# A change to a kernel

A Trainium2 kernel in raw Bass. Each change is traced through the code before it is run; then its result is given, and at the end why.

## The inputs

From the reference program:

~~~python
D_MODEL = 1024
BATCH = 1
SEQ = 256
DEPTH = 2
DEC_BATCH = 8
DEC_SEQ = 16
PAST_LEN = 512
CHUNK = 64
N_A = max(1, DEPTH // 2)
N_B = DEPTH - N_A
EPS = 1e-6
D_FF = 2816
PLE_DIM = 256
SSM_EXPAND = 2
D_INNER = SSM_EXPAND * D_MODEL
SSM_HEAD_DIM = 64
SSM_HEADS = D_INNER // SSM_HEAD_DIM
SSM_GROUPS = 4
SSM_HPG = SSM_HEADS // SSM_GROUPS
D_STATE = 128
CONV_W = 4
GN = SSM_GROUPS * D_STATE
CONV_DIM = D_INNER + 2 * GN
IN_A = D_INNER + CONV_DIM + SSM_HEADS
SSD_CHUNK = CHUNK
MLA_HEADS = 16
Q_LORA = 512
KV_LORA = 256
QK_NOPE = 64
QK_ROPE = 32
V_HEAD = 64
ROPE_BASE = 10000.0
ATTN_SCALE = (QK_NOPE + QK_ROPE) ** -0.5
Q_BLOCK = 128
kernel_name = 'yoco_ssd_mla_macaron_stream_step'
~~~

The reference program's inputs, by name, type and shape:

~~~text
x_prompt: float32 [1, 256, 1024]
x_sample: float32 [8, 16, 1024]
p_prompt: float32 [2, 1, 256, 256]
p_sample: float32 [2, 8, 16, 256]
state_conv: float32 [1, 8, 3, 3072]
state_ssm: float32 [1, 8, 32, 64, 128]
cache_kv_latent: float32 [8, 512, 256]
cache_k_rope: float32 [8, 512, 32]
ln_ffn1: float32 [2, 1024]
w1_gate: float32 [2, 1024, 2816]
w1_up: float32 [2, 1024, 2816]
w1_down: float32 [2, 2816, 1024]
ln_mix: float32 [2, 1024]
ln_ffn2: float32 [2, 1024]
w2_gate: float32 [2, 1024, 2816]
w2_up: float32 [2, 1024, 2816]
w2_down: float32 [2, 2816, 1024]
ln_ple: float32 [2, 1024]
w_ple_in: float32 [2, 256, 1024]
w_ple_gate: float32 [2, 1024, 1024]
a_in_proj: float32 [1, 1024, 5152]
a_conv_w: float32 [1, 4, 3072]
a_conv_b: float32 [1, 3072]
a_dt_bias: float32 [1, 32]
a_A_log: float32 [1, 32]
a_D: float32 [1, 32]
a_norm: float32 [1, 2048]
a_out_proj: float32 [1, 2048, 1024]
ln_kv: float32 [1024]
w_kv_a: float32 [1024, 288]
kv_norm: float32 [256]
kr_norm: float32 [32]
w_kv_b: float32 [256, 2048]
k_norm: float32 [64]
b_w_dq: float32 [1, 1024, 512]
b_q_norm: float32 [1, 512]
b_w_q_b: float32 [1, 512, 1536]
b_qn_nope: float32 [1, 64]
b_qn_rope: float32 [1, 32]
b_w_o: float32 [1, 1024, 1024]
~~~

## The kernel

This version passes the check below. Parts that the changes do not touch are left out, as marked.

~~~python
import concourse.bass as bass
from concourse import mybir
from contextlib import ExitStack
import numpy as np
F32 = mybir.dt.float32
F32R = mybir.dt.float32r
ALU = mybir.AluOpType
ACT = mybir.ActivationFunctionType
AX = mybir.AxisListType
P = 128
D_MODEL = 1024
SEQ, STREAMS, STEPS = 256, 8, 16
TOK = SEQ + STREAMS * STEPS
TT = TOK // P
# ... lines 15 to 19 left out
HEADS, HD, GROUPS, N = 32, 64, 4, 128
# ... lines 21 to 24 left out
PAST = 512
KEYS = PAST + STEPS
MH, NOPE, ROPE, VH = 16, 64, 32, 64
QD = NOPE + ROPE
# ... lines 29 to 31 left out
SLOTS = 4
# ... lines 33 to 57 left out
def build(nc, T):
    ctx = ExitStack()
    with ctx:
# ... lines 61 to 71 left out
        ident = sb("ident", [P, P])
        ones = sb("ones", [P, P])
        std = sb("std", [P, TOK])
        rstd = sb("rstd", [P, 2, TOK])
# ... lines 76 to 79 left out
        bank = [pair[i // 2][:, i % 2, :] for i in range(8)]
# ... lines 81 to 88 left out
        with ExitStack() as ssd:
# ... lines 90 to 96 left out
            facc = sb("facc", [P, KD, TOK], F32, ssd)
            zs = sb("zs", [P, 4, TOK], F32, ssd)
            xsT = sb("xsT", [P, 4, TOK], F32, ssd)
            BC = sb("BC", [P, 2, TOK], F32, ssd)
# ... lines 101 to 124 left out
            S = sb("S", [P, STREAMS, 512], F32, ssd)
# ... lines 126 to 137 left out
        with ExitStack() as mla:
# ... lines 139 to 150 left out
            cTh = sb("cTh", [P, 2, 2, KEYS], F32R, mla)
            ckv = sb("ckv", [P, TT, KV_LORA], F32, mla)
            cT = sb("cT", [P, 2, TOK], F32, mla)
# ... lines 154 to 158 left out
            with ExitStack() as split:
                cTb = sb("cTb", [P, 2, 2, KEYS], F32, split)
            cTl = sb("cTl", [P, 2, 2, KEYS], F32R, mla)
# ... lines 162 to 173 left out
        craw = lowA[:, 2560:3584].rearrange("p (k t) -> p k t", k=2)
# ... lines 175 to 185 left out
        rsT = std
        rsT2 = sqt
        ksq = sqacc[:, :, :].rearrange("p a t -> p (a t)")[:, 0:STREAMS * 4 * MH].rearrange(
# ... lines 189 to 203 left out
        blk = sem("blk")
# ... lines 205 to 207 left out
        filled = sem("filled")
# ... lines 209 to 226 left out
        conv_done = sem("conv_done")
# ... lines 228 to 237 left out
        bt_ps = sem("bt_ps")
        y_rstd = sem("y_rstd")
        xw_ready = sem("xw_ready")
        bm_ready = sem("bm_ready")
        g_ps = sem("g_ps")
# ... lines 243 to 262 left out
        f_evac = sem("f_evac")
# ... lines 264 to 283 left out
        past_hi = sem("past_hi")
        past_lo = sem("past_lo")
# ... lines 286 to 288 left out
        past_std = sem("past_std")
        past_rstd = sem("past_rstd")
# ... lines 291 to 296 left out
        rs_turn_ps = sem("rs_turn_ps")
        rs_ev = sem("rs_ev")
        rs_st = sem("rs_st")
# ... lines 300 to 335 left out
        c_ld = [sem(f"c_ld{i}") for i in range(2)]
        rope_ld = sem("rope_ld")
        cn_ld = [sem(f"cn_ld{i}") for i in range(2)]
        sc_ps = sem("sc_ps")
# ... lines 340 to 350 left out
        EX_BANK = (0, 1, 4, 5)
# ... lines 352 to 354 left out
        CRED = SLOTS
        IN_BANK = (6, 7, 1, 2, 6, 7, 6, 7, 6, 7)
        def in_block(g, b):
            return MIX + 1 + MIX_ORDER.index(("in", g, b))
        def out_block(g, b):
            return MIX + 1 + MIX_ORDER.index(("out", g, b))
# ... lines 361 to 371 left out
        def f_pair(g, b):
            return pair[b % 2 if g == GROUPS - 1 or (g == GROUPS - 2 and b >= 2) else 2][:, :, 0:TOK]
# ... lines 374 to 376 left out
        def tiles(t, w=P):
            return slice(t * w, (t + 1) * w)
        def bc(ap, shape, axis):
            return ap.unsqueeze(axis).broadcast_to(shape)
# ... lines 381 to 383 left out
        def rs_past(b0, b1, at, n):
            return bass.AP(rs_rows.tensor, b0 * MH * KEYS + at, [[KEYS, MH * (b1 - b0)], [1, n]])
# ... lines 386 to 440 left out
        def _(pool):
            c = [KD]
            def step(ins):
                c[0] += 1
                ins.then_inc(sq_step, 1)
                pool.wait_ge(sq_step, c[0])
# ... lines 447 to 522 left out
            for e in range(4 * TT):
# ... lines 524 to 531 left out
                pool.tensor_tensor(qr[:, :, H2:ROPE], qr[:, :, H2:ROPE], xs_[:, :, 0:H2], ALU.add).then_inc(q_rows_ready, 1)
# ... lines 533 to 535 left out
            pool.dma_start(kr_rows, krT[NOPE:QD, SEQ:TOK]).then_inc(rope_ld, 16)
            pool.memset(Pb[:, :, KEYS:640], 0.0).then_inc(filled, 1)
            for b in range(STREAMS):
                if b >= 2:
                    pool.wait_ge(past_ps, 8 * (b - 1))
                pool.dma_start(cTb[:, b % 2, :, 0:PAST], T["cacheT"][b]).then_inc(c_ld[b % 2], 16)
                if b == 2:
                    pool.wait_ge(rs_ev, 1)
                    pool.dma_start(bass.AP(rs_rows.tensor, PAST, [[KEYS, MH], [MH * KEYS, STREAMS], [1, STEPS]]),
                                   rsT2[0:MH, P:2 * P]).then_inc(rs_st, 16)
                elif b == 3:
                    pool.wait_ge(stack_hi, 2)
                    for x in (xh, xl):
                        for r in range(2):
                            pool.dma_start(x[ROPE * r:ROPE * r + ROPE, :, SEQ:TOK], x[NOPE:QD, :, SEQ:TOK]).then_inc(rope_ld, 16)
# ... lines 551 to 553 left out
            def past_keys(b):
                if b < 2:
                    pool.wait_ge(past_ps, 8 * (STREAMS - 1 + b))
                    pool.dma_start(cTb[:, b, :, 0:PAST], T["cacheT"][b]).then_inc(c_ld[b], 16)
                else:
                    pool.wait_ge(qc_ps, 8)
                    pool.wait_ge(past_lo, STREAMS + b)
                    pool.dma_start(craw, T["cacheT"][b]).then_inc(c_ld[b % 2], 16)
            def past_rope(b):
# ... lines 563 to 566 left out
                pool.dma_start(kraw[:, 0:PAST], T["krcT"][b]).then_inc(rope_ld, 16)
                pool.dma_start(kraw[:, PAST:KEYS], kr_spread(b)).then_inc(rope_ld, 16)
            past_keys(0)
            past_rope(0)
            pool.wait_ge(rs_ev, 2)
            pool.dma_start(rs_past(0, 6, 0, 3 * P), rsT[0:6 * MH, :]).then_inc(rs_st, 16)
            pool.dma_start(rs_past(0, 6, 3 * P, P), rsT2[0:6 * MH, 0:P]).then_inc(rs_st, 16)
            past_keys(1)
# ... lines 575 to 586 stand in the diff
            pool.dma_start(praw, T["p"][1]).then_inc(p_ld, 16)
            squares(7)
            for k in range(KD):
# ... lines 590 to 593 left out
        def _(act):
            A = nc.scalar.activation
            c = [0]
            def step(ins):
                c[0] += 1
                ins.then_inc(act_chain, 1)
                act.wait_ge(act_chain, c[0])
            def hi_split(n, i=0):
# ... lines 602 to 605 left out
                act.wait_ge(blk, i * SLOTS + (n + 1))
                w = WIDTH[n]
                A(whi[:, r, 0:w], raw[:, r, 0:w], ACT.Copy).then_inc(hi_ready, 1)
# ... lines 609 to 612 left out
            def x_hi(m, k):
                act.wait_ge(h_new, 8 * m + k + 1)
                A(xh[:, k, :], h[:, k, :], ACT.Copy, scale=gains[:, m, k:k + 1]).then_inc(xh_ready, 1)
            def gate_up(u, m=None):
                base = BASE[f"gu{u}"]
                def pair(i, n0, last=False):
                    for j in range(2):
# ... lines 620 to 622 left out
                        A(tg[:, j, :], tg[:, j, :], ACT.Silu).then_inc(sg_ready, 1)
# ... lines 624 to 626 left out
                        A(ah[:, i * 2 + (n0 // 2 + j), :], tu[:, j, :], ACT.Copy).then_inc(ah_ready, 1)
# ... lines 628 to 634 left out
            def down(u, m):
                for j in range(KD):
                    if u % 2 and j == KD - 2:
                        act.wait_ge(p_ld, 16 * (4 + u // 2))
                        A(phi[:, :, :], praw, ACT.Copy).then_inc(ph_ready, 1)
# ... lines 640 to 642 left out
            def kx_hi(k):
                act.wait_ge(h_new, 32 + k + 1)
                A(kxh[:, k, :], h[:, k, :], ACT.Copy, scale=gains[:, NORMS, k:k + 1]).then_inc(kxh_ready, 1)
            def ple_act(l, m):
                for i in range(2):
                    n = BASE[f"pi{l}"] + i
                    hi_split(n + 3)
                    act.wait_ge(blk, CRED + n + 1)
                    if i:
                        norm_std(m)
                    for jj in range(4):
                        A(pin[:, 4 * i + jj, :], bank[PIN_BANK[4 * i + jj]][:, 0:TOK], ACT.Copy).then_inc(pin_ready, 1)
# ... lines 655 to 661 left out
            for r in range(AHEAD):
                act.wait_ge(raw_loaded[r], 16)
                A(whi[:, r, 0:WIDTH[r]], raw[:, r, 0:WIDTH[r]], ACT.Copy).then_inc(hi_ready, 1)
# ... lines 665 to 676 left out
            def silu(g, b):
                s = b % 2
                act.wait_ge(conv_ready, 6 * g + b + 1)
                dst = xsT[:, b, :] if b < 4 else BC[:, b - 4, :]
                A(dst[:, 0:SEQ], cy[:, s, 0:SEQ], ACT.Silu)
                A(dst[:, SEQ:TOK].rearrange("p (s t) -> p s t", t=STEPS), samp(cy[:, s, :])[:, :, 0:STEPS],
                  ACT.Silu).then_inc(conv_done, 1)
            def in_proj(g, b):
# ... lines 685 to 690 stand in the diff
                    act.wait_ge(in_evac, 10 * g + b + 1)
                    A(cy[:, s, 0:CW], xp[:, s, 0:CW], ACT.Identity, bias=cw[:, ch, CONV_W:CONV_W + 1],
                      scale=cw[:, ch, 0:1]).then_inc(c0_ready, 1)
# ... lines 694 to 699 stand in the diff
                hi_split(out_block(g, b) + 3)
            def dt_exps():
                act.preload_act_table(ACT.Exp)
                act.wait_ge(dt_dve, 1)
                A(dts[:, 1, :], dts[:, 1, :], ACT.Exp)
                step(A(dv[1], dv[0], ACT.Abs))
                A(dv[2], dv[1], ACT.Exp, scale=-1.0).then_inc(dt_act, 1)
                act.preload_act_table(ACT.Ln)
# ... lines 708 to 716 stand in the diff
                A(dec[:, 0:STREAMS, :], bank[5][:, 0:STREAMS * HEADS].rearrange("p (s h) -> p s h", h=HEADS), ACT.Exp)
                A(dec[:, STREAMS, :], bank[0][:, 128:160], ACT.Exp).then_inc(da_ready, 1)
            def seg_diff(g, t):
# ... lines 720 to 724 left out
            def seg_exp(g, t):
                A(seg[:, t, :], seg[:, t, :], ACT.Exp, scale=-1.0).then_inc(decay_ready, 1)
            def z_gate(g, i):
                act.wait_ge(in_evac, 10 * g + 7 + i)
                A(zs[:, i, :], zs[:, i, :], ACT.Silu).then_inc(z_done, 1)
            def y_split(g, i):
                act.wait_ge(y_ready, 4 * g + i + 1)
                A(y_hi(g, i), zs[:, i, :], ACT.Copy, scale=ang[:, 4 * g + i:4 * g + i + 1]).then_inc(yh_ready, 1)
# ... lines 733 to 735 left out
            def x_square(k):
                A(facc[:, k, :], h[:, k, :], ACT.Square).then_inc(sq_step, 1)
            for g in range(GROUPS):
# ... lines 739 to 754 left out
                    seg_diff(g, 0)
                in_proj(g, 4)
                if g:
# ... lines 758 to 766 stand in the diff
                elif not last:
                    seg_diff(g, 2)
                    out_proj(g - 1, 3)
# ... lines 770 to 808 left out
            A(rstd[:, 0, :], bank[5][:, 0:TOK], ACT.Copy).then_inc(y_std, 1)
# ... lines 810 to 870 left out
            def q_evac(e):
                cg, t = divmod(e, TT)
                act.wait_ge(q_turn_ps, e + 1)
                src = bank[6 + e % 2][0:QD, :].rearrange("p (h t) -> p h t", h=4)
# ... lines 875 to 924 left out
            def key_weights(k):
                A(wkh[:, k, :], wk[:, k, :], ACT.Copy).then_inc(wk_hi, 1)
            def value_evac(v):
                act.wait_ge(vp_ps, v + 1)
                A(Vp[:, v // 2, 512 * (v % 2):512 * (v % 2) + 512], bank[6 + v % 2][:, :], ACT.Copy).then_inc(vp_ev, 1)
            def past_split(b):
                act.wait_ge(c_ld[b % 2], 16 * (b // 2 + 1))
                A(cTh[:, b % 2, :, 0:PAST], cTb[:, b % 2, :, 0:PAST], ACT.Copy).then_inc(past_hi, 1)
# ... lines 933 to 950 left out
            def p_turned(x):
                act.wait_ge(pt_ps, x + 1)
                A(PT[:, x % 2, :], bank[2 if x % 2 else 6][:, 0:384], ACT.Copy).then_inc(pt_ev, 1)
            act.preload_act_table(ACT.Exp)
# ... lines 955 to 960 stand in the diff
                for i in range(3):
                    past_square(8 * y + i)
                p_turned(2 * y)
                p_turned(2 * y + 1)
                if y == 0:
                    A(rsT2[0:MH, P:2 * P], bank[2][0:MH, 384:512], ACT.Copy).then_inc(rs_ev, 1)
# ... lines 967 to 972 left out
                else:
                    act.wait_ge(rs_turn_ps, 2)
                    A(rsT[0:6 * MH, :], bank[2][0:6 * MH, 0:3 * P], ACT.Copy)
                    A(rsT2[0:6 * MH, 0:P], bank[2][0:6 * MH, 3 * P:4 * P], ACT.Copy).then_inc(rs_ev, 1)
                past_square(8 * y + 5)
                act.wait_ge(po_ps, 2 * y + 2)
# ... lines 979 to 984 stand in the diff
                    act.wait_ge(q_kept, 12)
                    A(z[NOPE:QD, :, SEQ:TOK], Qs[NOPE:QD, 4 * y - 4:4 * y, :, :].rearrange("p b h q -> p (b h q)").rearrange(
                        "p (k c) -> p k c", k=KD), ACT.Copy).then_inc(stack_hi, 1)
                past_square(8 * y + 7)
# ... lines 989 to 1006 stand in the diff
                    ins = A(QCh[:, k, :, 2 * j:2 * j + 2, :],
                            bank[QC_BANK[j % 4]][:, tiles(k, 2 * P)].rearrange("p (h b q) -> p b h q", h=2, b=STREAMS), ACT.Copy)
                ins.then_inc(qc_hi, 1)
                if j == 5:
                    act.preload_act_table(ACT.Exp)
            def s_exp(u):
                s, o = u % 2, 64 + 8 * (u % 2)
                act.wait_ge(s_max_ready, u + 1)
                A(Pb[:, s, 0:KEYS], Pb[:, s, 0:KEYS], ACT.Exp, bias=sm[:, o + 2:o + 3], scale=SCALE,
                  accum_out=sm[:, o + 4:o + 5]).then_inc(s_exp_ready, 1)
            def s_turned(u):
# ... lines 1018 to 1021 left out
                A(PTs[:, b % 2, 0:4, tiles(g)], bank[6].rearrange("p (k q) -> p k q", k=4), ACT.Copy)
                A(PTs[:, b % 2, 4, tiles(g)], bank[0][:, 0:P], ACT.Copy).then_inc(pt_ev, 1)
            def s_latent(n):
                b, k = divmod(n, 2)
                act.wait_ge(po_ps, MH + n + 1)
                A(OL[:, k, b, :, :], bank[1 if k else 7][:, 0:256].rearrange("p (h q) -> p h q", h=MH),
# ... lines 1028 to 1037 stand in the diff
                if u >= 2:
                    s_latent(u - 2)
# ... lines 1040 to 1045 stand in the diff
            for n in range(UNITS - 2, UNITS):
                s_latent(n)
            for i in range(4):
                act.wait_ge(s_head_ps, i + 1)
                A(xh[:, 2 * i:2 * i + 2, SEQ:TOK], bank[HEAD_BANK[i]][:, 0:2 * P].rearrange("p (y q) -> p y q", y=2),
                  ACT.Copy).then_inc(oh_ready, 1)
# ... lines 1052 to 1056 left out
            act.wait_ge(blk, CRED + WO + 8)
# ... lines 1058 to 1063 left out
        def _(dve):
            V = nc.vector
            c = [0]
            def step(ins):
                c[0] += 1
                ins.then_inc(dve_chain, 1)
                dve.wait_ge(dve_chain, c[0])
            def lo_split(n, i=0):
# ... lines 1072 to 1075 left out
                V.tensor_tensor(wlo[:, r, 0:w], raw[:, r, 0:w], whi[:, r, 0:w].bitcast(F32),
                                ALU.subtract).then_inc(lo_ready, 1)
            def norm_rstd(m):
                dve.wait_ge(std_ready, m + (m < 5))
                V.reciprocal(rstd[:, m % 2, :], std[:, :]).then_inc(rstd_ready, 1)
                dve.wait_ge(rstd_ready, m + (m < 5))
            def x_lo(m, k):
                dve.wait_ge(xh_ready, 8 * m + k + 1)
                V.scalar_tensor_tensor(out=xl[:, k, :], in0=h[:, k, :], scalar=gains[:, m, k:k + 1],
                                       in1=xh[:, k, :].bitcast(F32), op0=ALU.mult, op1=ALU.subtract).then_inc(xl_ready, 1)
            def gate_up(u, m, norm_sums=None, behind=None):
                base, r = BASE[f"gu{u}"], rstd[:, m % 2, :]
                def pair(i, n0, last=False):
                    for j in range(2):
                        n, fs = base + n0 + 2 * j, KF * u + n0 // 2 + j
                        dve.wait_ge(blk, i * SLOTS + (CRED + n + 2))
# ... lines 1092 to 1172 left out
            def evac(g, b):
                n, s = in_block(g, b), b % 2
                dve.wait_ge(blk, CRED + n + 1)
                src = bank[IN_BANK[b]]
# ... lines 1177 to 1201 left out
            def dt_step(i):
                if i == 0:
                    V.tensor_tensor(dt_heads, bank[4][0:HEADS, 0:TOK], r[0:HEADS, :], ALU.mult).then_inc(dt_ready, 1)
                if i == 1:
                    dve.wait_ge(dtT_ps, 1)
                    V.tensor_tensor(dv[0], bank[5][:, 0:96].rearrange("p (t h) -> p t h", t=TT),
                                    bc(dts[:, 0, :], (P, TT, HEADS), 1), ALU.add).then_inc(dt_dve, 1)
                if i == 2:
                    dve.wait_ge(dt_act, 1)
                    V.tensor_scalar(dv[3], dv[2], 1.0, None, ALU.add).then_inc(dt_dve, 1)
# ... lines 1212 to 1216 left out
                if i == 3:
# ... lines 1218 to 1221 left out
                    step(V.scalar_tensor_tensor(out=aR[:, :, :], in0=dtR[:, :, :], scalar=-1.0,
                                                in1=bc(dts[:, 1, :], (P, TT, HEADS), 1), op0=ALU.mult, op1=ALU.mult))
                    V.tensor_tensor(am, bc(aR[:, 2, :], (P, STREAMS, HEADS), 1), bc(ind[:, :], (P, STREAMS, HEADS), 2),
                                    ALU.mult).then_inc(dtR_ready, 1)
                if i == 6:
                    dve.wait_ge(dtT_ps, 2)
                    step(V.tensor_copy(acs[:, :, :], bank[0][:, 0:96].rearrange("p (t h) -> p t h", t=TT)))
                    V.tensor_tensor(toend[:, :, :], bank[0][:, 96:192].rearrange("p (t h) -> p t h", t=TT), acs[:, :, :],
                                    ALU.subtract).then_inc(acs_ready, 1)
            def b_rows(g):
                dve.wait_ge(bt_ps, g + 1)
                step(V.tensor_copy(Brow[:, :, :], bank[3][:, 0:TOK].rearrange("p (t n) -> p t n", t=TT)))
                V.tensor_tensor(Bm[:, :, :], bc(Brow[:, 2, :], (P, 2, P), 1), bc(par[:, :], (P, 2, P), 2), ALU.mult)
                dve.wait_ge(filled, 3)
                V.tensor_copy(bass.AP(Cm, 0, [[STREAMS * 32, P], [64, STREAMS // 2], [32 + STEPS, 2], [1, STEPS]]),
                              BC[:, 1, SEQ:TOK].rearrange("p (j e t) -> p j e t", e=2, t=STEPS)).then_inc(bm_ready, 1)
            def x_rows(g, t):
                hd, hs = (P, HPG, HD), slice(HPG * g, HPG * g + HPG)
                dve.wait_ge(xt_ps, 3 * g + t + 1)
                v3 = xdt[:, t, :].rearrange("p (h d) -> p h d", h=HPG)
                step(V.tensor_tensor(v3, bank[t][:, :].rearrange("p (h d) -> p h d", h=HPG), bc(dtR[:, t, hs], hd, 2),
                                     ALU.mult))
                V.tensor_tensor(xw[:, t, :].rearrange("p (h d) -> p h d", h=HPG), v3, bc(toend[:, t, hs], hd, 2),
                                ALU.mult).then_inc(xw_ready, 1)
            def g_mask(g):
                dve.wait_ge(g_ps, g + 1)
                V.tensor_tensor(Gm[:, :], bank[5][:, 0:TOK], mask[:, :, :].rearrange("p t l -> p (t l)"),
                                ALU.mult).then_inc(gm_ready, 1)
            def decay_cb(g, t):
# ... lines 1251 to 1253 left out
                V.tensor_tensor(v, v, bc(Gm[:, tiles(t)], (P, HPG, P), 1), ALU.mult).then_inc(decay_cb_ready, 1)
            def y_old(g, k):
# ... lines 1256 to 1259 left out
                V.tensor_tensor(yoff[:, k, :].rearrange("p (h d) -> p h d", h=HPG),
                                bank[3 if k else 4][:, :].rearrange("p (h d) -> p h d", h=HPG),
                                bc(eacs[:, k + 1, HPG * g:HPG * g + HPG], (P, HPG, HD), 2), ALU.mult).then_inc(yo_ready, 1)
# ... lines 1263 to 1267 left out
            def state_second(g):
# ... lines 1269 to 1271 left out
                V.tensor_tensor(S1[:, :], S1[:, :], bank[5][:, :], ALU.add).then_inc(s1_ready, 1)
            def state_add(g, r):
                dve.wait_ge(state_ps, 4 * g + 3 + r // 2)
                for i in (2 * r, 2 * r + 1):
                    b = SORDER[i]
                    dve.wait_ge(s_dec, 8 * g + i + 1)
                    V.tensor_tensor(S[:, b, :], S[:, b, :], state_bank(g, i)[:, :], ALU.add).then_inc(state_ready, 1)
            def y_rows(g):
                dve.wait_ge(y_tile_ps, 3 * g + 3)
                for i in range(5):
                    if i < 4:
                        dve.wait_ge(z_done, 4 * g + i + 1)
                        V.scalar_tensor_tensor(out=xsT[:, i, :], in0=xsT[:, i, :], scalar=dcol[:, 4 * g + i:4 * g + i + 1],
                                               in1=bank[i][:, 0:TOK], op0=ALU.mult, op1=ALU.add).then_inc(y_evac, 1)
                        dve.wait_ge(y_evac, 4 * g + i + 1)
                        V.tensor_tensor(zs[:, i, :], zs[:, i, :], xsT[:, i, :], ALU.mult).then_inc(y_ready, 1)
                    if i:
                        dve.wait_ge(yh_ready, 4 * g + i)
                        V.scalar_tensor_tensor(out=y_lo(g, i - 1), in0=zs[:, i - 1, :],
                                               scalar=ang[:, 4 * g + i - 1:4 * g + i], in1=y_hi(g, i - 1).bitcast(F32),
                                               op0=ALU.mult, op1=ALU.subtract).then_inc(yl_ready, 1)
            def f_add(g, b):
                two = slice(2 * b, 2 * b + 2)
                dve.wait_ge(blk, CRED + out_block(g, b) + 1)
                if g == 0:
                    V.tensor_copy(facc[:, two, :], f_pair(g, b)).then_inc(f_evac, 2)
                else:
                    V.tensor_tensor(facc[:, two, :], facc[:, two, :], f_pair(g, b), ALU.add).then_inc(f_evac, 2)
            def y_square_sum(g):
                for i in range(4):
                    dve.wait_ge(y_sq, 4 * g + i + 1)
                    if g or i > 1:
                        dve.wait_ge(sq_step, y_summed(g) + i - 4)
                        V.tensor_tensor(sqacc[:, 0, :], sqacc[:, 0, :], zs[:, i, :], ALU.add).then_inc(sq_step, 1)
                    elif i == 1:
                        V.tensor_tensor(sqacc[:, 0, :], zs[:, 0, :], zs[:, 1, :], ALU.add).then_inc(sq_step, 1)
# ... lines 1308 to 1319 stand in the diff
            conv(0, 0)
            evac(0, 1)
            dt_step(1)
# ... lines 1323 to 1379 left out
            step(V.reciprocal(rows[:, 0, :], rows[:, 0, :]))
            V.tensor_tensor(std[:, :].rearrange("p (t l) -> p t l", t=TT), bc(ident[:, :], (P, TT, P), 1),
                            bc(rows[:, 0, :], (P, TT, P), 2), ALU.mult).then_inc(y_rstd, 1)
            lo_split(n + 3)
            f_add(GROUPS - 1, 0)
            dve.wait_ge(y_std, 2)
            for b in range(2):
                residual(b)
# ... lines 1388 to 1393 stand in the diff
                x_lo(2, k)
            lo_split(n + 6)
            def norm_square_sum():
                dve.wait_ge(sq_step, y_summed(GROUPS - 1) + 2)
                step(V.tensor_tensor(sqacc[:, 0, :], facc[:, 0, :], facc[:, 1, :], ALU.add))
                for k in range(2, KD):
# ... lines 1400 to 1402 left out
                    ins = V.tensor_tensor(sqacc[:, 0, :], sqacc[:, 0, :], facc[:, k, :], ALU.add)
# ... lines 1404 to 1418 left out
            def token_rows(x):
                dve.wait_ge(row_std, x + 1)
                V.reciprocal(rows[:, x, :], rows[:, x, :]).then_inc(rows_ready, 1)
                dve.wait_ge(rows_ready, x + 1)
            token_rows(0)
            dve.wait_ge(blk, CRED + KV + 3)
# ... lines 1425 to 1468 left out
            for cg in range(4):
# ... lines 1470 to 1472 left out
                for t in range(TT):
# ... lines 1474 to 1485 left out
                    src = bank[3 * (cg % 2) + t][:, 0:384].rearrange("p (h d) -> p h d", h=4)
# ... lines 1487 to 1497 left out
            for w in range(ITEMS):
# ... lines 1499 to 1502 left out
                if w >= 4:
                    V.reciprocal(rsn[:, 8 * (w - 4):8 * (w - 4) + 8], sm[:, o + 8:o + 16]).then_inc(key_rows_ready, 1)
# ... lines 1505 to 1510 left out
                src = bank[EX_BANK[w % 4]][:, :].rearrange("p (h d) -> p h d", h=8)
                kv_ = kn[:, w % 2, :].rearrange("p (h d) -> p h d", h=8)
                V.tensor_copy(kv_[:, :, NOPE:QD], bc(krow[:, w // 2, NOPE:QD], (P, 8, ROPE), 1))
                V.tensor_tensor(kv_[:, :, 0:NOPE], src, bc(sm[:, o + 16:o + 24], (P, 8, NOPE), 2), ALU.mult).then_inc(key_rows_ready, 1)
            def key_weights(k):
                dve.wait_ge(wk_hi, k + 1)
                V.tensor_tensor(wkl[:, k, :], wk[:, k, :], wkh[:, k, :].bitcast(F32), ALU.subtract).then_inc(wk_lo, 1)
            def past_split(b):
                dve.wait_ge(past_hi, b + 1)
                V.tensor_tensor(cTl[:, b % 2, :, 0:PAST], cTb[:, b % 2, :, 0:PAST], cTh[:, b % 2, :, 0:PAST].bitcast(F32),
                                ALU.subtract).then_inc(past_lo, 1)
# ... lines 1522 to 1526 left out
            def p_max(x):
# ... lines 1528 to 1531 left out
                V.tensor_tensor(Pb[:, s, 0:384], bank[4 + s][:, 0:384], mk, ALU.add).then_inc(p_masked, 1)
# ... lines 1533 to 1540 left out
            def p_norm(x):
                s, o = x % 2, 48 + 8 * (x % 2)
                dve.wait_ge(p_exp_ready, x + 1)
                step(V.reciprocal(sm[:, o + 6:o + 8], sm[:, o + 4:o + 6]))
                V.tensor_scalar(Pb[:, s, 0:128], Pb[:, s, 0:128], sm[:, o + 6:o + 7], None, ALU.mult)
                V.tensor_scalar(Pb[:, s, 128:384], Pb[:, s, 128:384], sm[:, o + 7:o + 8], None, ALU.mult).then_inc(p_ready, 1)
            p_max(0)
            p_max(1)
# ... lines 1549 to 1554 stand in the diff
                for i in range(8):
                    past_sums(8 * y + i)
                    if i == 2 and more:
# ... lines 1558 to 1560 left out
                    if i == 5:
                        if more:
                            p_norm(2 * y + 2)
                        dve.wait_ge(oh_ready, y + 1)
                        V.tensor_tensor(xl[:, y, 0:SEQ], bank[7 if y % 2 else 3][:, 0:SEQ], xh[:, y, 0:SEQ].bitcast(F32),
# ... lines 1566 to 1571 stand in the diff
                        z, b0 = ((xh, 0), (xl, 4))[y - 3]
                        dve.wait_ge(rope_ld, 80)
                        V.tensor_tensor(z[NOPE:QD, :, SEQ:TOK],
                                        Qs[NOPE:QD, b0:b0 + 4, :, :].rearrange("p b h q -> p (b h q)").rearrange(
                                            "p (k c) -> p k c", k=KD), z[NOPE:QD, :, SEQ:TOK].bitcast(F32),
                                        ALU.subtract).then_inc(stack_lo, 1)
# ... lines 1578 to 1595 stand in the diff
                    ins = V.tensor_tensor(QCl[:, k, :, 2 * j:2 * j + 2, :],
                                          bank[QC_BANK[j % 4]][:, tiles(k, 2 * P)].rearrange("p (h b q) -> p b h q", h=2, b=STREAMS),
                                          QCh[:, k, :, 2 * j:2 * j + 2, :].bitcast(F32), ALU.subtract)
# ... lines 1599 to 1601 left out
            def s_max(u):
                s, o = u % 2, 64 + 8 * (u % 2)
                p, r = (t[:, s, 0:KEYS].rearrange("p (a t) -> p a t", a=2) for t in (Pb, kn))
                dve.wait_ge(pt_ps, MH + max(u - 1, 0))
                dve.wait_ge(rk_ld[s], 16 * (u // 2 + 1))
                dve.wait_ge(sc_ps, u + 1)
                step(V.tensor_tensor(p, pair[1][:, :, 0:KEYS // 2], r, ALU.mult))
                V.tensor_tensor(p, p, pair[2][:, :, 0:KEYS // 2], ALU.add).then_inc(s_added, 1)
                dve.wait_ge(s_added, u + 1)
                step(V.reduce_max(sm[:, o:o + 1], Pb[:, s, 0:KEYS], axis=AX.X))
                V.tensor_scalar(sm[:, o + 2:o + 3], sm[:, o:o + 1], -SCALE, None, ALU.mult).then_inc(s_max_ready, 1)
# ... lines 1613 to 1620 stand in the diff
                step(V.reciprocal(sm[:, o + 5:o + 6], sm[:, o + 4:o + 5]))
# ... lines 1622 to 1629 stand in the diff
                lo_split(WO + b)
            for i in range(4):
                two = slice(2 * i, 2 * i + 2)
                dve.wait_ge(oh_ready, MH // 2 + i + 1)
                V.tensor_tensor(xl[:, two, SEQ:TOK], bank[HEAD_BANK[i]][:, 0:2 * P].rearrange("p (y q) -> p y q", y=2),
                                xh[:, two, SEQ:TOK].bitcast(F32), ALU.subtract).then_inc(ol_ready, 1)
            for b in range(6):
                lo_split(WO + b + 3)
                dve.wait_ge(blk, CRED + WO + b + 1)
                V.tensor_tensor(h[:, b, :], h[:, b, :], bank[2 + b % 4][:, 0:TOK], ALU.add).then_inc(h_new, 1)
# ... lines 1640 to 1642 left out
            for b in (6, 7):
                dve.wait_ge(blk, CRED + WO + b + 1)
                V.tensor_tensor(h[:, b, :], h[:, b, :], bank[2 + b % 4][:, 0:TOK], ALU.add).then_inc(h_new, 1)
# ... lines 1646 to 1652 left out
        def _(pe):
            M = nc.tensor.matmul
# ... lines 1655 to 1667 left out
            def norm_sum(m):
                pe.wait_ge(sq_done, m + 1)
                M(bank[NORM_BANK[m]][:, 0:TOK], ones[:, :], sqacc[:, m % 2, :], start=True, stop=True).then_inc(ms_ready, 1)
# ... lines 1671 to 1743 left out
            ins.then_inc(blk, 1)
            norm_sum(1)
            def in_proj(g, b):
# ... lines 1747 to 1754 left out
                product(bank[IN_BANK[b]][:, 0:TOK], n % SLOTS, 0, KD, *X, True, True).then_inc(blk, 1)
            def out_proj(g, b):
                n = out_block(g, b)
                weights(n)
                for x in range(2):
# ... lines 1760 to 1764 left out
                    else:
                        pe.wait_ge(f_evac, 8 * g + j - (3 if g == GROUPS - 1 else 1))
# ... lines 1767 to 1771 left out
                ins.then_inc(blk, 1)
# ... lines 1773 to 1778 left out
            def decay_sums():
                pe.wait_ge(dtR_ready, 1)
                for t in range(TT):
                    M(bank[0][:, 32 * t:32 * t + 32], mask[:, t, :], aR[:, t, :], start=True, stop=True)
                    M(bank[0][:, 96 + 32 * t:128 + 32 * t], ones[:, :] if t < 2 else same[:, :], aR[:, t, :],
                      start=True, stop=True)
                for t in range(TT):
                    M(bank[4][0:HEADS, tiles(t)], aR[:, t, :], mask[:, t, :], start=True, stop=True)
# ... lines 1787 to 1810 stand in the diff
                pe.wait_ge(s_ld, 16 * (g + 1))
                pe.wait_ge(bm_ready, g + 1)
                for e in range(2):
                    for j in range(4):
                        b = 2 * j + e
                        ins = M(bank[3][32 * j:32 * j + 32, :], Cm[:, b, :], S[:, b, :], start=e == 0, stop=e == 1)
# ... lines 1817 to 1819 left out
                M(bank[5][:, :], Brow[:, 1, :], xw[:, 1, :], start=True, stop=True).then_inc(state_ps, 1)
            def old_state(g):
                pe.wait_ge(s1_ready, 2 * g + 1)
                M(bank[4][:, :], BC[:, 1, tiles(1)], S1[:, :], start=True, stop=True).then_inc(y_old_ps, 1)
# ... lines 1824 to 2091 left out
            def s_scores(u):
                b, g = divmod(u, 2)
                s = b % 2
                if g == 0:
                    pe.wait_ge(past_lo, STREAMS + b + 1)
# ... lines 2097 to 2109 left out
                ins.then_inc(sc_ps, 1)
# ... lines 2111 to 2125 left out
            pe.wait_ge(rs_ev, 2)
# ... lines 2127 to 2130 left out
            absorb(7)
            for u in range(UNITS):
                if u == 0:
# ... lines 2134 to 2140 stand in the diff
                    pe.wait_ge(rs_ev, 3)
                if u >= 2:
                    s_values(u - 2)
                pe.wait_ge(p_ready, MH + u + 1)
                pe.wait_ge(pt_ev, MH + u)
                for j in range(5):
                    ins = nc.tensor.transpose(bank[6][:, tiles(j)] if j < 4 else bank[0][:, 0:P], Pb[:, u % 2, tiles(j)], ident[:, :])
# ... lines 2148 to 2158 left out
            for b in range(6):
# ... lines 2160 to 2166 left out
                ins.then_inc(blk, 1)
# ... lines 2168 to 2170 left out
            for k in range(KD):
                for b in (6, 7):
                    ins = product(bank[2 + b % 4][:, 0:TOK], (WO + b) % SLOTS, k, k + 1, *X, k == 0, k == KD - 1)
                    if b == 6 and k == KD - 1:
                        ins.then_inc(blk, 1)
                if k < KD - 1:
                    ins.then_inc(wo_ps, 1)
            ins.then_inc(blk, 1)
# ... lines 2179 to 2187 left out
    A = {k: np.asarray(v) for k, v in inp.items()}
# ... lines 2189 to 2296 left out
~~~

## The check

Each version is built for the chip and then run in the instruction-level simulator with its race detector on. The run must end, and the outputs must be finite and agree with the reference within bounds. A version can fail by a data race, a semaphore race, a deadlock, NaN or inf, wrong values, a read of memory that it has not written, or a refusal by the build. The simulator fills memory that was never written with NaN and refuses most reads of bytes that still belong to an earlier tile.

## Change 1, to the kernel above

~~~diff
--- before.py
+++ after.py
@@ -575,12 +575,13 @@
             pool.wait_ge(p_masked, MH)
             pool.memset(vnew, 0.0).then_inc(filled, 1)
             past_rope(1)
-            pool.wait_ge(rs_ev, 3)
-            pool.dma_start(rs_past(6, 8, 0, 3 * P), rsT[0:2 * MH, :]).then_inc(rs_st, 16)
-            pool.dma_start(rs_past(6, 8, 3 * P, P), rsT2[0:2 * MH, 0:P]).then_inc(rs_st, 16)
             for b in range(2, STREAMS):
                 past_keys(b)
                 past_rope(b)
+                if b == 2:
+                    pool.wait_ge(rs_ev, 3)
+                    pool.dma_start(rs_past(6, 8, 0, 3 * P), rsT[0:2 * MH, :]).then_inc(rs_st, 16)
+                    pool.dma_start(rs_past(6, 8, 3 * P, P), rsT2[0:2 * MH, 0:P]).then_inc(rs_st, 16)
             pool.wait_ge(cn_ld[1], 32 * 4)
             pool.wait_ge(cn_ld[1], 16 * 4)
             squares(6)
@@ -685,6 +686,9 @@
                 s = b % 2
                 if g or b:
                     hi_split(in_block(g, b) + 3)
+                if b == 5 and g == 0:
+                    act.preload_act_table(ACT.Exp)
+                    decay_rows()
                 if b < 6:
                     ch = channels(g, b)
                     step(A(samp(xp[:, s, :])[:, :, 0:3], cstate[:, ch, :].rearrange("p (s t) -> p s t", t=3), ACT.Copy))
@@ -694,6 +698,9 @@
                     A(cout[:, ch, 0:3], xp[:, s, SEQ:SEQ + 3], ACT.Copy)
                     A(cout[:, ch, 3:27].rearrange("p (s t) -> p s t", t=3), samp(xp[:, s, :])[:, :, STEPS:STEPS + 3],
                       ACT.Copy).then_inc(cout_ready, 1)
+                if b == 5 and g == 0:
+                    decay_exps()
+                    act.preload_act_table(ACT.Silu)
                 if 1 <= b <= 6 and (g or 1 < b < 6):
                     silu(g, b - 1)
             def out_proj(g, b):
@@ -708,9 +715,10 @@
             def dt_log():
                 act.wait_ge(dt_dve, 2)
                 A(dv[6], dv[3], ACT.Ln).then_inc(dt_act, 1)
-            def decay_exps():
+            def decay_rows():
                 act.wait_ge(dtT_ps, 2)
                 A(acsT[:, :], bank[4][0:HEADS, 0:TOK], ACT.Copy)
+            def decay_exps():
                 act.wait_ge(acs_ready, 1)
                 A(toend[:], toend[:], ACT.Exp)
                 A(eacs[:], acs[:], ACT.Exp)
@@ -758,9 +766,6 @@
                     seg_diff(g, 1)
                 if g and not last:
                     out_proj(g - 1, 2)
-                if g == 0:
-                    decay_exps()
-                    act.preload_act_table(ACT.Silu)
                 in_proj(g, 5)
                 if g == 0:
                     silu(0, 5)
@@ -955,6 +960,13 @@
             value_evac(2)
             p_exp(0)
             p_exp(1)
+            def keys_split(b):
+                s = b % 2
+                act.wait_ge(c_ld[s], 16 * (STREAMS // 2 + b // 2 + 1))
+                if b >= 2:
+                    act.wait_ge(sc_ps, 2 * b - 2)
+                A(cTh[:, s, :, 0:PAST], craw if b >= 2 else cTb[:, s, :, 0:PAST], ACT.Copy)
+                A(cTh[:, s, :, PAST:KEYS], cT[:, :, SEQ + STEPS * b:SEQ + STEPS * b + STEPS], ACT.Copy).then_inc(past_hi, 1)
             value_evac(3)
             past_split(1)
             for y in range(MH // 2):
@@ -979,6 +991,8 @@
                 A(xh[:, y, 0:SEQ], bank[7 if y % 2 else 3][:, 0:SEQ], ACT.Copy).then_inc(oh_ready, 1)
                 if 2 <= y + 1 < STREAMS:
                     past_split(y + 1)
+                elif y + 1 == STREAMS:
+                    keys_split(0)
                 past_square(8 * y + 6)
                 if y in (1, 2):
                     z = (xh, xl)[y - 1]
@@ -989,18 +1003,14 @@
                 if y == MH // 2 - 2:
                     act.wait_ge(past_sum, 48)
                     A(ksq[:, :, 0:6], ksq[:, :, 0:6], ACT.Sqrt, bias=EPS, scale=1.0 / NOPE).then_inc(past_std, 1)
-            def keys_split(b):
-                s = b % 2
-                act.wait_ge(c_ld[s], 16 * (STREAMS // 2 + b // 2 + 1))
+            def rope_split(b):
                 if b >= 2:
                     act.wait_ge(sc_ps, 2 * b - 2)
-                A(cTh[:, s, :, 0:PAST], craw if b >= 2 else cTb[:, s, :, 0:PAST], ACT.Copy)
-                A(cTh[:, s, :, PAST:KEYS], cT[:, :, SEQ + STEPS * b:SEQ + STEPS * b + STEPS], ACT.Copy).then_inc(past_hi, 1)
                 act.wait_ge(rope_ld, 80 + 32 * (b + 1))
                 A(k_stack(b), kraw, ACT.Copy).then_inc(stack_hi, 1)
             act.wait_ge(past_sum, 8 * STREAMS)
             A(ksq[:, :, 6:8], ksq[:, :, 6:8], ACT.Sqrt, bias=EPS, scale=1.0 / NOPE).then_inc(past_std, 1)
-            keys_split(0)
+            rope_split(0)
             for j in range(8):
                 act.wait_ge(qc_ps, j + 1)
                 for k in range(2):
@@ -1028,10 +1038,7 @@
                   ACT.Copy).then_inc(s_out_kept, 1)
             s_exp(0)
             keys_split(1)
-            act.wait_ge(rs_turn_ps, 3)
-            act.wait_ge(rs_st, 16 * 3)
-            A(rsT[0:2 * MH, :], bank[1][0:2 * MH, 0:3 * P], ACT.Copy)
-            A(rsT2[0:2 * MH, 0:P], bank[1][0:2 * MH, 3 * P:4 * P], ACT.Copy).then_inc(rs_ev, 1)
+            rope_split(1)
             for u in range(UNITS):
                 if u % 2 and u // 2 + 2 < STREAMS:
                     keys_split(u // 2 + 2)
@@ -1040,6 +1047,13 @@
                 if u + 1 < UNITS:
                     s_exp(u + 1)
                 s_turned(u)
+                if u % 2 and u // 2 + 2 < STREAMS:
+                    rope_split(u // 2 + 2)
+                if u == 1:
+                    act.wait_ge(rs_turn_ps, 3)
+                    act.wait_ge(rs_st, 16 * 3)
+                    A(rsT[0:2 * MH, :], bank[1][0:2 * MH, 0:3 * P], ACT.Copy)
+                    A(rsT2[0:2 * MH, 0:P], bank[1][0:2 * MH, 3 * P:4 * P], ACT.Copy).then_inc(rs_ev, 1)
             act.wait_ge(sc_ps, UNITS)
             for b in range(AHEAD):
                 hi_split(WO + b)
@@ -1308,12 +1322,22 @@
             def out_proj(g, b):
                 lo_split(out_block(g, b) + 3)
                 f_add(g, b)
+            def residual_part(b):
+                two = slice(2 * b, 2 * b + 2)
+                dve.wait_ge(f_evac, 8 * (GROUPS - 1))
+                step(V.tensor_tensor(facc[:, two, :], facc[:, two, :], bc(rstd[:, 0, :], (P, 2, TOK), 1), ALU.mult))
+                step(V.tensor_tensor(h[:, two, :], h[:, two, :], facc[:, two, :], ALU.add))
             def residual(b):
                 two = slice(2 * b, 2 * b + 2)
-                if b:
+                if 0 < b < 3:
                     f_add(GROUPS - 1, b)
-                dve.wait_ge(f_evac, 8 * (GROUPS - 1) + 2 * b + 2)
-                step(V.tensor_tensor(facc[:, two, :], facc[:, two, :], bc(rstd[:, 0, :], (P, 2, TOK), 1), ALU.mult))
+                if b < 3:
+                    dve.wait_ge(f_evac, 8 * (GROUPS - 1) + 2 * b + 2)
+                    src = facc[:, two, :]
+                else:
+                    dve.wait_ge(blk, CRED + out_block(GROUPS - 1, b) + 1)
+                    src = f_pair(GROUPS - 1, b)
+                step(V.tensor_tensor(facc[:, two, :], src, bc(rstd[:, 0, :], (P, 2, TOK), 1), ALU.mult))
                 V.tensor_tensor(h[:, two, :], h[:, two, :], facc[:, two, :], ALU.add).then_inc(h_new, 2)
             dt_step(0)
             evac(0, 0)
@@ -1388,6 +1412,8 @@
                 lo_split(n + 4 + b)
                 x_lo(2, 2 * b)
                 x_lo(2, 2 * b + 1)
+                if b == 0:
+                    residual_part(3)
             residual(2)
             residual(3)
             for k in range(4, KD):
@@ -1549,6 +1575,14 @@
             key_weights(1)
             p_norm(0)
             p_norm(1)
+            def keys_split(b):
+                s = b % 2
+                new = slice(SEQ + STEPS * b, SEQ + STEPS * b + STEPS)
+                dve.wait_ge(past_hi, STREAMS + b + 1)
+                V.tensor_tensor(cTl[:, s, :, 0:PAST], craw if b >= 2 else cTb[:, s, :, 0:PAST], cTh[:, s, :, 0:PAST].bitcast(F32),
+                                ALU.subtract)
+                V.tensor_tensor(cTl[:, s, :, PAST:KEYS], cT[:, :, new], cTh[:, s, :, PAST:KEYS].bitcast(F32),
+                                ALU.subtract).then_inc(past_lo, 1)
             past_split(1)
             for y in range(MH // 2):
                 more = y + 1 < MH // 2
@@ -1566,6 +1600,8 @@
                                         ALU.subtract).then_inc(ol_ready, 1)
                         if 2 <= y + 1 < STREAMS:
                             past_split(y + 1)
+                        elif y + 1 == STREAMS:
+                            keys_split(0)
                     if i == 6 and more:
                         p_norm(2 * y + 3)
                     if y in (3, 4) and i == 0:
@@ -1578,18 +1614,11 @@
                     if not more and i < 3:
                         dve.wait_ge(past_std, 1)
                         V.reciprocal(ksq[:, :, 2 * i:2 * i + 2], ksq[:, :, 2 * i:2 * i + 2]).then_inc(past_rstd, 1)
-            def keys_split(b):
-                s = b % 2
-                new = slice(SEQ + STEPS * b, SEQ + STEPS * b + STEPS)
-                dve.wait_ge(past_hi, STREAMS + b + 1)
-                V.tensor_tensor(cTl[:, s, :, 0:PAST], craw if b >= 2 else cTb[:, s, :, 0:PAST], cTh[:, s, :, 0:PAST].bitcast(F32),
-                                ALU.subtract)
-                V.tensor_tensor(cTl[:, s, :, PAST:KEYS], cT[:, :, new], cTh[:, s, :, PAST:KEYS].bitcast(F32),
-                                ALU.subtract).then_inc(past_lo, 1)
+            def rope_split(b):
                 lo = slice(ROPE, 2 * ROPE)
                 dve.wait_ge(stack_hi, 2 + b + 1)
                 V.tensor_tensor(k_stack(b)[lo, :], kraw[lo, :], k_stack(b)[lo, :].bitcast(F32), ALU.subtract).then_inc(stack_lo, 1)
-            keys_split(0)
+            rope_split(0)
             def absorbed(j):
                 dve.wait_ge(qc_hi, j + 1)
                 for k in range(2):
@@ -1613,8 +1642,6 @@
             s_max(0)
             absorbed(6)
             absorbed(7)
-            dve.wait_ge(past_std, 2)
-            V.reciprocal(ksq[:, :, 6:8], ksq[:, :, 6:8]).then_inc(past_rstd, 1)
             for u in range(UNITS):
                 s, o = u % 2, 64 + 8 * (u % 2)
                 dve.wait_ge(s_exp_ready, u + 1)
@@ -1622,8 +1649,14 @@
                 V.tensor_scalar(Pb[:, s, 0:KEYS], Pb[:, s, 0:KEYS], sm[:, o + 5:o + 6], None, ALU.mult).then_inc(p_ready, 1)
                 if u == 0:
                     keys_split(1)
+                    rope_split(1)
+                elif u % 2 == 0 and u // 2 + 1 < STREAMS:
+                    rope_split(u // 2 + 1)
                 if u + 1 < UNITS:
                     s_max(u + 1)
+                if u == 0:
+                    dve.wait_ge(past_std, 2)
+                    V.reciprocal(ksq[:, :, 6:8], ksq[:, :, 6:8]).then_inc(past_rstd, 1)
                 if u % 2 and u // 2 + 2 < STREAMS:
                     keys_split(u // 2 + 2)
             for b in range(AHEAD):
@@ -1787,24 +1820,26 @@
                 M(bank[5][:, 0:STREAMS * HEADS], ones[:, :], am.rearrange("p s h -> p (s h)"), start=True,
                   stop=True).then_inc(dtT_ps, 1)
             def turns(g):
-                pe.wait_ge(conv_done, 6 * g + 6)
+                pe.wait_ge(conv_done, 6 * g + 4)
                 if g:
                     pe.wait_ge(state_ready, 8 * g)
-                for t in range(TT):
-                    ins = nc.tensor.transpose(bank[3][:, tiles(t)], BC[:, 0, tiles(t)], ident[:, :])
-                ins.then_inc(bt_ps, 1)
-                if g:
-                    pe.wait_ge(f_evac, 8 * g - (4 if g == GROUPS - 1 else 0))
                 else:
                     pe.wait_ge(acs_ready, 1)
                     pe.wait_ge(da_ready, 1)
                 for t in range(TT):
-                    ins = M(bank[5][:, tiles(t)], BC[:, 0, tiles(t)], BC[:, 1, tiles(t)], start=True, stop=True)
-                ins.then_inc(g_ps, 1)
-                for t in range(TT):
                     for i in range(4):
                         ins = nc.tensor.transpose(bank[t][:, tiles(i)], xsT[:, i, tiles(t)], ident[:, :])
                     ins.then_inc(xt_ps, 1)
+                pe.wait_ge(conv_done, 6 * g + 5)
+                for t in range(TT):
+                    ins = nc.tensor.transpose(bank[3][:, tiles(t)], BC[:, 0, tiles(t)], ident[:, :])
+                ins.then_inc(bt_ps, 1)
+                pe.wait_ge(conv_done, 6 * g + 6)
+                if g:
+                    pe.wait_ge(f_evac, 8 * g - (4 if g == GROUPS - 1 else 0))
+                for t in range(TT):
+                    ins = M(bank[5][:, tiles(t)], BC[:, 0, tiles(t)], BC[:, 1, tiles(t)], start=True, stop=True)
+                ins.then_inc(g_ps, 1)
             def first_states(g):
                 pe.wait_ge(xw_ready, 3 * g + 1)
                 M(bank[4][:, :], Brow[:, 0, :], xw[:, 0, :], start=True, stop=True).then_inc(state_ps, 1)
@@ -2134,7 +2169,7 @@
                     pe.wait_ge(qc_ev, 8)
                 if u + 1 < UNITS:
                     s_scores(u + 1)
-                if u == 0:
+                if u == 1:
                     pe.wait_ge(past_rstd, 4)
                     rs_turn(bank[1], 6, 8)
                 if u == 3:
~~~

### Trace

1. Hunks in order.
 - Pool: the `rs_past(6, 8, ...)` DMAs and `rs_ev` 3 wait move behind `past_keys(2)`, `past_rope(2)`.
 - ACT `in_proj`: `decay_rows` and `decay_exps` enter block (0,5) (banks 4, 5, 0; `da_ready`); the old call goes.
 - ACT: `keys_split(0)` moves to y=7 (`cTh` slot 0, `past_hi`); `rope_split` is separated (`stack_hi`).
 - ACT unit loop: `rsT`/`rsT2` evacuation moves to the end of u=1.
 - DVE: `residual_part(3)` is new; `residual(3)` reads PSUM `f_pair(3,3)` and skips `f_add`.
 - DVE: `keys_split`/`rope_split` likewise; the `ksq` 6:8 reciprocal moves behind `s_max(1)`.
 - PE `turns`: xsT transposes (banks 0-2) go first, then bank 3, then bank 5. PE `rs_turn(bank[1],6,8)` moves to u=1.

2. Pool order. At b=2, `past_keys(2)` waits `qc_ps` 8 and `past_lo` 10. The tenth `past_lo` is DVE `keys_split(1)` at u=0, fed by ACT `keys_split(1)` before its loop. Next come `past_rope(2)` and `rs_ev` 3. ACT gives `rs_ev` 3 at the end of u=1, behind `keys_split(2)` (c_ld[0] at 16*(4+1+1)=96, met by `past_keys(2)`) and `rope_split(2)` (`rope_ld` 80+96=176, met by `past_rope(2)`). Both loads are issued before Pool waits, so no cycle forms. Left before the b=2 loads, that wait would have closed one; the move matches.

3. PE side. At u=1, PE issues `s_scores(2)`, waits `past_rstd` 4 and turns into bank 1. DVE gives three increments at y=7 and the fourth at u=0 after `s_max(1)`, which needs `sc_ps` 2 from PE at u=0. ACT waits `rs_turn_ps` 3 after `s_turned(1)`. Bank 1's next writer is `s_values(1)` at u=3, behind `pe.wait_ge(rs_ev, 3)`; `s_values(0)` goes to bank 7, and scores use pairs 1 and 2, banks 2-5. The bank's absorption reads end before `pe.wait_ge(qc_ev, 8)` at u=0. Closed.

4. Could the `rk_ld` loads need the late rows? `s_max(2)` needs `rk_ld[0]` 32, and ACT reaches `rs_ev` 3 only after `s_exp(2)`. The loading queue's waits are left out. Rows for streams 6 and 7 first matter at u=12. The load for u=0 cannot have needed `rs_st` 80, since the old `s_max(0)` preceded the fourth `past_rstd`. The rest is not printed.

5. `rsT` overwrite: ACT keeps `act.wait_ge(rs_st, 16 * 3)`, so the three earlier stores, which read `rsT` and `rsT2`, have landed (the full multiple of 16 means landed, per the Trainium skill's DMA page). The new stores come only after `rs_ev` 3, so 48 can be met by those three alone.

6. Early `keys_split(0)`. ACT at y=7 waits `c_ld[0]` 16*(4+0+1)=80: four past loads of slot 0 and `past_keys(0)`. Pool issued that after `past_ps` 8*7=56, so PE had finished streams 0-6, including stream 6 in slot 0. Stream 7 reads slot 1. The new `cTh` slot 0 write is therefore free. `past_hi` goes 8 (`past_split(7)` at y=6), then 9; DVE waits 9. `cTl` is allocated after the `split` stack closes, so it may share bytes with `cTb`. DVE's subtraction reads `cTb` and writes `cTl` at the same index, and ACT's read of `cTb` precedes `past_hi`. Order holds.

7. Can ACT stall at y=7 for ever? Its c_ld wait needs only PE stream 6 and Pool. ACT's wait sits between squares 61 and 62; `past_ps` 56 belongs to earlier work. DVE takes its part at i=5, after sums 61 and before 62, the same point. `cT` is read earlier than before: its writer is left out, but the `past_sum` wait formerly ahead concerned only `ksq` squares. No fault visible.

8. Rope by hand. ACT: `rope_split(0)` and (1) before the loop, (2) at u=1, (3) at u=3, (7) at u=11. DVE: (0) before, (1) at u=0, (2) at u=2, (7) at u=12; u=14 gives 8, excluded. DVE for b waits `stack_hi` 3+b, met at ACT's previous unit. PE needs stream 2 at `s_scores(4)`, u=3, after DVE u=2. ACT's reuse wait `sc_ps` 2b-2 stays for b≥2, giving two stack slots time. Stream 7 is first scored as unit 14, at PE u=13, after DVE u=12. Pool keeps order: `past_keys(3)` needs `past_lo` 11, from DVE at the end of u=1. No wait points forward.

9. Decay hunk. `decay_rows` waits `dtT_ps` 2 before c0 of block 5, where the old call already waited. `decay_exps` now follows `in_evac` 6 and `c0_ready` 6; only `da_ready` is later. PE's printed use of `da_ready` is in `turns(0)`, which is after the input blocks it needs. `acs_ready` comes from `dt_step(6)`, which the old order needed before c0 of block 5, so it cannot depend on that. Silu of block 4 follows the Silu preload.

10. `turns`. Does `conv_done` 6g+4 cover xsT blocks 0-3? At g=0 the call for `silu(0,0)` is left out, while (0,1) runs in `in_proj(0,2)`. `cy` has two slots and c0 of block 2 rewrites slot 0, so `silu(0,0)` must precede it. Four increments mean blocks 0-3; +5 covers `BC[:,0]`, +6 covers `BC[:,1]`. At g=0, banks 0 and 5 are free by `acs_ready` and `da_ready`, still ahead of the transposes.

11. Do banks 0-2 need the `f_evac` wait they now precede? For g=1 and 2 the pending pairs (0,b), (1,b) are pair[2], banks 4 and 5. For g=3, (2,0) and (2,1) are pair[2]; (2,2) and (2,3) use pairs 0 and 1, but the old wait was only 20, covering just b=0,1. It never protected banks 0-2 from them. Input blocks 2 and 3 used banks 1 and 2, evacuated before `conv_done` 6g+4. `state_ready` 8g stays first. Bank 5 still waits `f_evac`.

12. `x_rows(0,t)` reads ACT-written `toend` after `xt_ps`; PE waits `da_ready` before those transposes. DVE's `b_rows` waits for transposes that now come after xt, but xt waits on no `b_rows` result. No cycle.

13. `residual_part(3)`: facc 6,7 holds groups 0-2 by `f_evac` 24; it is multiplied by rstd and added to h 6,7 with a `step` after each. `residual(3)` then waits `blk` for out block (3,3), computes `f_pair*rstd` into facc and adds. The sum is (f012+f3)*rstd, the same value up to rounding. One PSUM input per instruction, fp32 SBUF output: legal. `h_new` rises only at the end, so `x_hi` and `x_square` for 6,7 see final h.

14. `f_evac` now ends at 24+6=30, not 32. PE `out_proj` for g=3 waits 24+j-3, at most 28. `residual(2)` waits 30, met by `f_add(3,2)`. Any later wait on 32 would hang; none is printed. Later reuse of banks 2 and 3 is in left-out PE lines; the printed lines show no fault.

15. Weighing: no certain fault was found. The riskiest new access is ACT's `cTh` slot 0 write at y=7, closed by `pool.wait_ge(past_ps, 8 * (STREAMS - 1 + b))` behind c_ld 80. Left over are an unseen `f_evac` 32 wait (a hang) and unseen row-load waits. The forecast is a pass.

Verdict before the run: it passes the check (chance of passing: 79 in 100).

### Result

The version failed with a data race.

~~~text
RaceCondition: Single-core race (core 0)
READ(BC) without proper synchronization with prior op WRITE(BC) which is Activation instruction #307, but this READ is only synchronized with Activation instructions through #305.
Prior Instruction I-1288 : ACT Activation out=[dt.float32@BC_set+640:[[768, 128], [1, 128]]] in=[dt.float32@cy_set+671:[[824, 128], [19, 8], [1, 16]], 0, 1, 0] func=ActivationFunctionType.Silu  update:S[conv_done]++1
Current Instruction I-3688 : DVE TensorCopy wait:S[filled]>=3 out=[dt.float32@Cm_set:[[256, 128], [64, 4], [48, 2], [1, 16]]] in=[dt.float32@BC_set+640:[[768, 128], [1, 128]]]  update:S[bm_ready]++1
~~~

## Trying a fix

The prior write is the second instruction of `silu(g, 5)`: offset 640 is `BC[:, 1, SEQ:TOK]` (384 + 256), and it increments `conv_done` to 6g+6. The read is the `Cm` copy in DVE `b_rows`, whose waits are `bt_ps` g+1 and `filled` 3. Before the change, `turns` gave `bt_ps` behind `conv_done` 6g+6, so that wait covered `BC[:, 1]` too. The change lowers the wait ahead of the bank 3 transposes to `pe.wait_ge(conv_done, 6 * g + 5)`, which covers only `BC[:, 0]`. Activation #307 therefore lies outside what DVE has seen. A repair must order the copy after block 5's Silu. A direct wait before the copy does so and leaves the earlier turns in place. PE's own reads of `BC[:, 1]` follow its 6g+6 wait, and `x_rows` reads no `BC`.

~~~diff
--- before.py
+++ after.py
@@ -1247,4 +1247,5 @@
                 step(V.tensor_copy(Brow[:, :, :], bank[3][:, 0:TOK].rearrange("p (t n) -> p t n", t=TT)))
                 V.tensor_tensor(Bm[:, :, :], bc(Brow[:, 2, :], (P, 2, P), 1), bc(par[:, :], (P, 2, P), 2), ALU.mult)
+                dve.wait_ge(conv_done, 6 * g + 6)
                 dve.wait_ge(filled, 3)
                 V.tensor_copy(bass.AP(Cm, 0, [[STREAMS * 32, P], [64, STREAMS // 2], [32 + STEPS, 2], [1, STEPS]]),
~~~

The new wait covers both Silu writes of `BC[:, 1]` in every group. It asks for nothing that the old `bt_ps` did not already imply at this point, so it closes no cycle; later `conv_done` increments follow the counted ones on ACT. The main risk is a second fault behind this early stop: a left-out wait on `f_evac` 32, which now ends at 30, or an unseen row-load wait. That leaves passing likely, not certain. Chance of passing: 79 in 100.

The patched version passed the check.

The run confirms that the wait orders the `Cm` copy behind block 5's Silu, and that the feared `f_evac` 32 hang and row-load faults did not stop the check; the version was not run on a chip. The patch cures the race. DVE again makes the copy only after block 5's Silu, as before the change, while `Brow` and `Bm` may now go ahead of that Silu. Parts of ACT and PE are left out, so for other uses of `BC`, and for the absence of a cycle, the passing run is the evidence. No hunk is proven alone.

## Why change 1 failed

An increment vouches only for what its producer waited for or did before it. The rule follows from the code; the Trainium skill's architecture page agrees that engines synchronise only through semaphores. Before the change, PE's wait on all six blocks of a group stood ahead of `bt_ps`, and DVE inherited it. On a chip DVE could copy old bytes into `Cm`, which feeds the bank 3 matmul with `S`; no run shown measured wrong values from this.

The trace in hindsight. Step 12 missed the fault, though its sentences hold: "`b_rows` waits for transposes that now come after xt, but xt waits on no `b_rows` result. No cycle." It tested `b_rows` for deadlock only and did not list its reads. Step 10 had the needed fact, "+5 covers `BC[:,0]`, +6 covers `BC[:,1]`", but applied it to PE alone.

Step 13 did not check that `rstd[:, 0, :]` is ready for the early `residual_part(3)`; the printed `dve.wait_ge(y_std, 2)` ahead of the residual loop is the wait in question. Step 15 ranked the `cTh` write as the riskiest access, though the `turns` hunk lowered a wait that another engine relied on. The `f_evac` 32 hang left open in step 14 did not occur: the patched version, with the same `residual`, passes.

To carry over. When a wait is lowered or moved behind an increment, take every consumer of that increment on other engines and check each buffer that it reads or writes from there on, not only the signalled one, against what the increment and the consumer's other waits still vouch for.
